# A change to a kernel

A Trainium2 kernel in raw Bass. Each change is traced through the code before it is run; then its result is given, and at the end why.

## The inputs

From the reference program:

~~~python
D_MODEL = 1024
BATCH = 1
SEQ = 1024
DEPTH = 2
CHUNK = 64
N_EVEN = (DEPTH + 1) // 2
N_ODD = DEPTH // 2
A_HEADS = 8
A_KV_HEADS = 2
A_HEAD_DIM = 64
A_WINDOW = 128
A_WIN_CHUNKS = A_WINDOW // CHUNK
ROPE_THETA = 10000.0
B_HEADS = 4
B_HEAD_DIM = 128
B_CONV = 4
NORM_EPS = 1e-6
C_WIDTH = D_MODEL
C_HEADS = 4
C_BLOCK = C_WIDTH // C_HEADS
C_CONV = 4
C_EXP = 8.0
N_GROUPS = 4
EXPERTS_PER_GROUP = 8
N_EXPERTS = N_GROUPS * EXPERTS_PER_GROUP
TOP_K_INNER = 2
D_EXPERT = 512
MOE_BLOCK = 128
DN_ALPHA = (2.0 * DEPTH) ** 0.25
DN_BETA = (8.0 * DEPTH) ** -0.25
LN_EPS = 1e-5
A_Q = A_HEADS * A_HEAD_DIM
A_KV = A_KV_HEADS * A_HEAD_DIM
B_W = B_HEADS * B_HEAD_DIM
HYB_IN = A_Q + 2 * A_KV + 4 * B_W + 2 * B_HEADS
HYB_MIX = A_Q + B_W
HYB_SPLITS = [A_Q, A_Q + A_KV, A_Q + 2 * A_KV, A_Q + 2 * A_KV + 3 * B_W,
              A_Q + 2 * A_KV + 4 * B_W, A_Q + 2 * A_KV + 4 * B_W + B_HEADS]
kernel_name = "hybrid_swa_deltanet_rglru_hmoe"
F32 = jnp.float32
~~~

The reference program's inputs, by name, type and shape:

~~~text
x: float32 [1, 1024, 1024]
positions: int32 [1, 1024]
hyb_w_in: float32 [1, 1024, 2824]
hyb_sinks: float32 [1, 8]
hyb_conv_w: float32 [1, 4, 1536]
hyb_a_log: float32 [1, 4]
hyb_dt_bias: float32 [1, 4]
hyb_norm_g: float32 [1, 128]
hyb_w_out: float32 [1, 1024, 1024]
rec_w_in: float32 [1, 1024, 2048]
rec_conv_w: float32 [1, 4, 1024]
rec_conv_b: float32 [1, 1024]
rec_w_a: float32 [1, 4, 256, 256]
rec_b_a: float32 [1, 1024]
rec_w_x: float32 [1, 4, 256, 256]
rec_b_x: float32 [1, 1024]
rec_lambda: float32 [1, 1024]
rec_w_out: float32 [1, 1024, 1024]
moe_rg_w: float32 [2, 1024, 4]
moe_rg_b: float32 [2, 4]
moe_re_w: float32 [2, 1024, 32]
moe_re_b: float32 [2, 32]
moe_w_gate: float32 [2, 32, 1024, 512]
moe_w_up: float32 [2, 32, 1024, 512]
moe_w_down: float32 [2, 32, 512, 1024]
ln_g: float32 [2, 2, 1024]
ln_b: float32 [2, 2, 1024]
~~~

## The kernel

This version passes the check below. Parts that the changes do not touch are left out, as marked.

~~~python
from contextlib import ExitStack
import numpy as np
import concourse.bass as bass
from concourse import mybir
from concourse.alu_op_type import AluOpType as ALU
ACT = mybir.ActivationFunctionType
F32 = mybir.dt.float32
F32R = mybir.dt.float32r
I32 = mybir.dt.int32
AX = mybir.AxisListType.X
P = 128
SEQ = 1024
D = 1024
NT = SEQ // P
KC = D // P
HALF = 512
A_HEADS, A_KV, A_HD = 8, 2, 64
# ... lines 18 to 20 left out
NORM_EPS, LN_EPS = 1e-6, 1e-5
ALPHA = 4.0 ** 0.25
# ... lines 23 to 25 left out
F = 512
# ... lines 27 to 35 left out
C_ID, C_UTRI, C_USTRICT, C_ONES = 0, P, 2 * P, 3 * P
# ... lines 37 to 45 left out
N_ROW = R_ROUTE + 2 * ROUTES
# ... lines 47 to 55 left out
    half = A_HD // 2
# ... lines 57 to 69 left out
    def __init__(self, eng, sem, base=0):
        self.eng, self.sem, self.base, self.n = eng, sem, base, 0
    def link(self, ins):
        self.n += 1
        ins.then_inc(self.sem, 1)
        self.eng.wait_ge(self.sem, self.base + self.n)
def program(nc, a, out):
    ctx = ExitStack()
    with ctx:
        def sb(name, shape, dt=F32, scope=ctx):
            return scope.enter_context(nc.sbuf_tensor(name, shape, dt))
        def sb_both(name, shape, scope=ctx):
# ... lines 82 to 85 left out
        def sem(name):
            stage_sems.append(nc.alloc_semaphore(name))
            return stage_sems[-1]
# ... lines 89 to 92 left out
        h_dram = nc.dram_tensor("h_rows", (SEQ, D), F32, kind="Internal").ap()
        y_dram = nc.dram_tensor("expert_rows", (2 * SEQ, D), F32, kind="Internal").ap()
        ps = ctx.enter_context(nc.psum_tensor("ps", [P, 8, HALF], F32))
        h, h_r = sb_both("h", [P, NT, D])
        hT, hT_r = sb_both("hT", [P, KC, SEQ])
        cst = sb("cst", [P, N_CONST])
        rows = sb("rows", [P, N_ROW])
        gates = sb("gates", [P, 2, NT])
# ... lines 101 to 106 left out
        for layer in range(2):
# ... lines 108 to 125 left out
        self.nc, self.a, self.sb, self.sem = nc, a, sb, sem
        self.sb_both, self.h_r, self.hT_r = sb_both, h_r, hT_r
        self.ps, self.h, self.hT, self.cst, self.rows = ps, h, hT, cst, rows
        self.gates, self.src_idx, self.dst_idx, self.ctl = gates, src_idx, dst_idx, ctl
        self.h_dram, self.y_dram = h_dram, y_dram
    def c(self, at, n=P):
        return self.cst[:, at:at + n]
# ... lines 133 to 144 left out
    nc, a, sb, sem = m.nc, m.a, m.sb, m.sem
# ... lines 146 to 148 left out
    scope = ExitStack()
# ... lines 150 to 170 left out
def project(m, qT, kT, v_tok, z, bkq, vb, vb_r, beta, g_raw):
    nc, a, sb, sem, ps, hT = m.nc, m.a, m.sb, m.sem, m.ps, m.hT
    scope = ExitStack()
    with scope:
# ... lines 175 to 189 left out
        eps = sb("eps", [P, 1], scope=scope)
# ... lines 191 to 197 left out
        proj, evac, post, fin = sem("projected"), sem("evacuated"), sem("posted"), sem("finished")
        conv, silu = sem("convolved"), sem("activated")
        s_dve, s_act, rooted = sem("proj_dve"), sem("proj_act"), sem("proj_rooted")
        x_taken, x_split, w_taken, w_split = (sem(x) for x in ("x_taken", "x_split", "w_taken", "w_split"))
        ang, trig, soft_in, soft_out, zero = sem("angle"), sem("trig"), sem("soft_in"), sem("soft_out"), sem("padded")
        PI = float(np.float32(3.1415925))
        with nc.Block() as block:
            @block.sync
            def _(sp):
                sp.dma_start(w_vs[:], a["w_vs"]).then_inc(s_wv, 16)
                for q in range(4):
                    cols = slice(2 * q * P, 2 * (q + 1) * P)
                    sp.dma_start(hT[:, :, cols], a["xT"][:, :, cols]).then_inc(s_x[q], 16)
                sp.dma_start(m.cst[:], a["cst"]).then_inc(s_in, 16)
                sp.dma_start(m.rows[:], a["rows"].partition_broadcast(P)).then_inc(s_in, 16)
                sp.dma_start(pos, a["positions"].partition_broadcast(P)).then_inc(s_in, 16)
                sp.dma_start(conv_w[:], a["conv_w"]).then_inc(s_in, 16)
                sp.dma_start(w_z[:], a["w_z"]).then_inc(s_wz, 16)
                for n in range(N_CH):
                    if n >= 2:
                        sp.wait_ge(proj, 2 * NT + n - 1)
                    sp.dma_start(w_ch[:, n % 2], a["w_ch"][n]).then_inc(s_w[n % 2], 16)
            @block.tensor
            def _(pe):
# ... lines 222 to 235 left out
                def main(n):
                    pe.wait_ge(w_split, n + 1)
                    pe.wait_ge(evac, 2 * NT if n < 2 else 2 * NT + n - 1)
                    for c in range(KC):
                        if n == 0:
                            pe.wait_ge(x_split, c + 1)
                        for u in range(2):
                            cols = slice(u * HALF, (u + 1) * HALF)
# ... lines 244 to 273 left out
            def _(act):
# ... lines 275 to 307 left out
                def root(n):
                    act.wait_ge(post, n + 1)
                    act.wait_ge(fin, n)
                    act.activation(tmp.rearrange("p (u f) -> p u f", u=2), ps[:, 4 + 2 * (n % 2):6 + 2 * (n % 2), :],
                                   ACT.Sqrt, bias=eps[:, 0:1]).then_inc(rooted, 1)
# ... lines 313 to 333 left out
            def _(v):
# ... lines 335 to 346 left out
                for k, dst in enumerate((sin, cos)):
# ... lines 348 to 355 left out
                    last = v.tensor_scalar(dst, dst, PI, -PI, ALU.min, ALU.max)
# ... lines 357 to 402 left out
                for n in range(N_CH):
                    if n >= N_QK:
# ... lines 405 to 409 left out
                        for k in range(1, CONV):
                            ins = v.scalar_tensor_tensor(acc, raw[:, n % 2, k:k + SEQ], conv_w[:, i, k:k + 1], acc,
# ... lines 412 to 420 left out
def attention(m, qT, kT, v_tok, z, inverse):
    nc, sb, sem, ps, hT = m.nc, m.sb, m.sem, m.ps, m.hT
    scope = ExitStack()
    C = P // 2
    with scope:
# ... lines 426 to 429 left out
        scored, masked, maxed, expsink, expd, normed = (sem(f"att_{x}") for x in
            ("scored", "masked", "maxed", "expsink", "exp", "normed"))
        turned, p_out, mixed, y_done = (sem(f"att_{x}") for x in ("p_turned", "p_out", "pv_done", "y_done"))
        s_dve, s_v, before = sem("att_dve"), sem("att_v_back"), sem("att_v_zero")
        raw = lambda t: ps[:, 2 * (t % 2):2 * (t % 2) + 2, :].rearrange("p b (h w) -> p (b h) w", w=P)
        with nc.Block() as block:
            @block.sync
            def _(sp):
                sp.dma_start(v_back[C:, :, :], v_tok[0:C, :, :]).then_inc(s_v, 16)
                sp.dma_start(v_back[0:C, 1:, :], v_tok[C:, 0:NT - 1, :]).then_inc(s_v, 16)
                inverse.load(sp)
                inverse.store(sp)
            @block.gpsimd
            def _(pool):
                pool.memset(v_back[0:C, 0, :], 0.0).then_inc(before, 1)
                norm_g = m.rows[:, None, R_NORM:R_NORM + P].to_broadcast([P, B_HEADS, P])
                for t in range(NT):
                    zt = z[:, t, :].rearrange("p (h w) -> p h w", w=P)
                    pool.tensor_tensor(zt, zt, norm_g, ALU.mult)
# ... lines 449 to 497 left out
            def _(v):
# ... lines 499 to 512 left out
                def normalise(t):
                    mt = mx[:, t % 3]
                    v.wait_ge(expd, t + 1)
                    steps.link(v.tensor_tensor(mt[:, 2, :], mt[:, 2, :], mt[:, 1, :], ALU.add))
                    steps.link(v.reciprocal(mt[:, 3, :], mt[:, 2, :]))
                    v.tensor_tensor(s[:, t % 3], s[:, t % 3], mt[:, 3, :, None].to_broadcast([P, A_HEADS, P]), ALU.mult
                                    ).then_inc(normed, 1)
# ... lines 520 to 526 left out
            def _(act):
                def exps(t):
# ... lines 529 to 533 left out
                    for hd in range(A_HEADS):
                        src = raw(t)[:, hd] if t else s[:, 0, hd]
                        ins = act.activation(s[:, t % 3, hd], src, ACT.Exp, scale=A_HD ** -0.5,
                                             bias=mt[:, 0, hd:hd + 1], accum_out=mt[:, 2, hd:hd + 1])
# ... lines 538 to 556 left out
SUB = 32
def delta_keys(m, bkq, kbg, kg, attnT, beta, g_raw, Gc, glast, at_dram, bt_dram, s_sys):
    nc, sb, sem, ps = m.nc, m.sb, m.sem, m.ps
    scope = ExitStack()
    H = B_HEADS
    with scope:
# ... lines 563 to 568 left out
        summed, gc_out, bg_exp, bg_out, b_turned, bt_out = (sem(f"dk_{x}") for x in
# ... lines 570 to 575 left out
        span = lambda t: slice(t * P, (t + 1) * P)
        with nc.Block() as block:
# ... lines 578 to 634 left out
            def _(pool):
                for t in range(NT):
                    j = t % 2
                    pool.wait_ge(expd, t + 1)
                    pool.tensor_tensor(decay[:, j], decay[:, j], m.cst[:, None, C_UTRI:C_UTRI + P].to_broadcast([P, H, P]),
                                       ALU.mult).then_inc(masked, 1)
                    pool.wait_ge(gexp, t + 1)
                    pool.wait_ge(kk, t + 1)
                    pool.tensor_tensor(bkq[:, 1, :, span(t)], bkq[:, 1, :, span(t)], expg[:, j], ALU.mult).then_inc(qg_out, 1)
            @block.vector
            def _(v):
# ... lines 646 to 655 left out
                for t in range(NT):
# ... lines 657 to 667 left out
                    v.tensor_tensor(bkq[:, 0, :, span(t)], both[:, :, 0, :], decay[:, j], ALU.mult).then_inc(at_out, 1)
                    v.tensor_tensor(attnT[:, :, span(t)], both[:, :, 1, :], decay[:, j], ALU.mult).then_inc(attn_out, 1)
            @block.sync
            def _(sp):
                sp.wait_ge(bt_out, 1)
                sp.dma_start(bt_dram, bT[:]).then_inc(s_sys, 16)
                for t in range(NT):
                    sp.wait_ge(at_out, t + 1)
                    for b in range(P // SUB):
                        rows = slice(SUB * b, SUB * (b + 1))
                        cols = slice(t * P + SUB * b, t * P + SUB * (b + 1))
                        sp.dma_start(at_dram[t, :, b].rearrange("h j i -> j h i"), bkq[rows, 0, :, cols]).then_inc(s_sys, 16)
class Inverse:
    def __init__(self, m, scope, at_dram, bt_dram, t_dram, s_sys, s_inv):
        sb, sem = m.sb, m.sem
# ... lines 683 to 687 left out
        self.written, self.stored = s_sys, s_inv
        self.loaded, self.ready = sem("iv_in"), sem("iv_ready")
# ... lines 690 to 693 left out
    def store(self, sp):
        for k, x in enumerate((self.T, self.A)):
            sp.wait_ge(self.ready, k + 1)
            sp.dma_start(self.t_dram[k].rearrange("t h b i c -> (t h b) i c"), x[:]).then_inc(self.stored, 16)
# ... lines 698 to 704 left out
    def eliminate(self, v, steps, j):
        rows, cols = SUB - 1 - j, j + 1
# ... lines 707 to 710 left out
        ins = v.tensor_tensor(below, below, part, ALU.subtract)
        if j < SUB - 2:
            steps.link(ins)
        else:
            ins.then_inc(self.ready, 1)
    def turn(self, v):
        v.wait_ge(self.ready, 1)
        v.tensor_copy(self.A[:], self.T[:].rearrange("p i c -> p c i")).then_inc(self.ready, 1)
# ... lines 719 to 725 left out
def delta_net(m, z, bkq, vb, kbg, kg, attnT, beta, glast, t_dram, s_inv):
    nc, sb, sem, ps, hT = m.nc, m.sb, m.sem, m.ps, m.hT
    scope = ExitStack()
    H = B_HEADS
    PAIRS = NT // 2
    with scope:
# ... lines 732 to 738 left out
        eps = sb("dn_eps", [P, 1], scope=scope)
# ... lines 740 to 742 left out
        span = lambda t: slice(t * P, (t + 1) * P)
# ... lines 744 to 751 left out
        squared, rms_out, s_dve = sem("dn_squared"), sem("dn_rms"), sem("dn_dve")
# ... lines 753 to 755 left out
        with nc.Block() as block:
            @block.gpsimd
            def _(pool):
                for x in (T, TT):
                    pool.memset(x[:], 0.0).then_inc(zero, 1)
            @block.sync
            def _(sp):
                sp.wait_ge(s_inv, 32)
                sp.wait_ge(zero, 4)
                for t in range(NT):
                    j = t % 2
                    if t >= 2:
                        sp.wait_ge(t5_out, t - 1)
                    for b in range(P // SUB):
                        at = slice(SUB * b, SUB * (b + 1))
                        for k, x in enumerate((T, TT)):
                            sp.dma_start(x[at, j, :, at], t_dram[k, t, :, b].rearrange("h i c -> i h c")).then_inc(s_t[j], 16)
                    for b in range(0, P // SUB, 2):
                        rows = slice(SUB * b, SUB * (b + 1))
                        to = slice(SUB * (b + 1), SUB * (b + 2))
                        sp.dma_start(C5[rows, j, :, to], bkq[rows, 0, :, t * P + SUB * (b + 1):t * P + SUB * (b + 2)]
                                     ).then_inc(s_t[j], 16)
                    if t >= 2:
                        sp.wait_ge(x6_mm, t - 1)
                    sp.dma_start(C6[0:P // 2, j, :, P // 2:], bkq[0:P // 2, 0, :, t * P + P // 2:(t + 1) * P]).then_inc(s_c6[j], 16)
# ... lines 781 to 866 left out
            def _(v):
                steps = Steps(v, s_dve)
                for x in (C5, C6):
                    v.memset(x[:], 0.0).then_inc(zero, 1)
                v.memset(eps[:], NORM_EPS).then_inc(zeroed, 1)
                v.memset(state[:, 0], 0.0).then_inc(s_out, 1)
                def scale(t, mm, bank_of, dst, done):
                    v.wait_ge(mm, t + 1)
                    v.tensor_tensor(dst[:, t % 2], bank(bank_of(t)), col(beta[:, t]), ALU.mult).then_inc(done, 1)
# ... lines 876 to 888 left out
                def next_state(t):
# ... lines 890 to 893 left out
                    for hd in range(H):
                        ins = v.scalar_tensor_tensor(state[:, 1 - j, hd], state[:, j, hd], glast[:, t, hd:hd + 1],
                                                     head(KV, hd), ALU.mult, ALU.add)
                    ins.then_inc(s_out, 1)
                def finish(t):
# ... lines 899 to 902 left out
                    steps.link(v.reciprocal(ms[:, j], ms[:, j]))
                    steps.link(v.tensor_tensor(o[:, j], bank(OB(t)), col(ms[:, j]), ALU.mult))
                    v.tensor_tensor(o[:, j], o[:, j], z[:, t, :].rearrange("p (h w) -> p h w", w=P), ALU.mult).then_inc(y_out, 1)
                for p in range(PAIRS + 1):
                    join, use = stages(p)
                    for t in join:
                        scale(t, x5_mm, XB, X5, x5_out)
# ... lines 910 to 915 left out
                    for t in join:
                        scale(t, x6_mm, XB, X6, x6_out)
# ... lines 918 to 926 left out
            def _(act):
                act.wait_ge(zeroed, 1)
                def copy_uw(t):
# ... lines 930 to 933 left out
                    act.activation(wT[:, j], bank(XB(t)), ACT.Copy)
                    act.activation(u[:, j], bank(TB(t)), ACT.Copy).then_inc(uw_out, 1)
                def rms(t):
# ... lines 937 to 944 left out
                    act.activation(ms[:, j], ms[:, j], ACT.Sqrt, scale=1.0 / P, bias=eps[:, 0:1]).then_inc(rms_out, 1)
                def copy_y(t):
                    act.wait_ge(y_turned, t + 1)
                    act.activation(hT[:, 4:8, span(t)], bank(YB), ACT.Copy).then_inc(y_done, 1)
# ... lines 949 to 955 left out
                        copy_y(t)
def recurrent(m, gate):
    nc, a, sb, sem, ps, hT = m.nc, m.a, m.sb, m.sem, m.ps, m.hT
    scope = ExitStack()
    with scope:
        w_ch, w_lo = m.sb_both("rw_ch", [P, 2, KC, P], scope=scope)
        w_hi = sb("rw_hi", [P, 2, KC, P], F32R, scope=scope)
        x_hi = sb("rx_hi", [P, KC, SEQ], F32R, scope=scope)
        x_lo = m.hT_r
        r, i, root, den = (m.h[:, 2 * k:2 * k + 2, :] for k in range(4))
        w_ax = sb("w_ax", [P, 2, 4, 2, 2 * P], scope=scope)
# ... lines 967 to 972 stand in the diff
        s_dve, ax_mm, ax_out, decays, scanned = sem("r_dve"), sem("ax_mm"), sem("ax_out"), sem("r_decays"), sem("scanned")
# ... lines 974 to 983 stand in the diff
            @block.sync
# ... lines 985 to 995 stand in the diff
                    j = n % 2
                    pe.wait_ge(w_split, n + 1)
                    if n >= 2:
                        pe.wait_ge(evac, n - 1)
                    for c in range(KC):
                        if n == 0:
                            pe.wait_ge(x_split, c + 1)
                        for hf in range(2):
                            cols = slice(hf * HALF, (hf + 1) * HALF)
                            mm = three(pe, ps[:, 2 * j + hf, :], (w_hi[:, j, c, :], w_lo[:, j, c, :]),
                                       (x_hi[:, c, cols], x_lo[:, c, cols]), c == 0, c == KC - 1)
                    mm.then_inc(proj, 1)
                def gates_of(c):
                    hd, q = c // 2, c % 2
                    pe.wait_ge(conv, 2 * hd + 2)
                    for x in range(2):
                        if c:
                            pe.wait_ge(ax_out, 2 * c + x - 1)
                        for hf in range(2):
                            for kt in range(2):
                                mm = pe.matmul(ps[:, 4 + 2 * x + hf, :], w_ax[:, x, hd, kt, q * P:(q + 1) * P],
                                               xr[:, 2 * hd + kt, hf * HALF:(hf + 1) * HALF], start=(kt == 0), stop=(kt == 1))
# ... lines 1018 to 1025 left out
            def _(act):
                def take_w(n):
                    act.wait_ge(s_w[n % 2], 16 * (n // 2 + 1))
                    act.activation(w_hi[:, n % 2], w_ch[:, n % 2], ACT.Copy).then_inc(w_taken, 1)
                take_w(0)
                for c in range(KC):
                    act.activation(x_hi[:, c, :], hT[:, c, :], ACT.Copy).then_inc(x_taken, 1)
                take_w(1)
                act.wait_ge(lam_in, 1)
                act.activation(rate[:, 1, :], rate[:, 1, :], ACT.Exp, scale=-1.0).then_inc(lam_exp, 1)
                act.wait_ge(zero, 1)
                for n in range(KC):
                    act.wait_ge(proj, n + 1)
                    if n >= 2:
                        act.wait_ge(conv, n - 1)
                    act.activation(raw[:, n % 2, CONV - 1:].rearrange("p (u f) -> p u f", u=2),
# ... lines 1042 to 1047 stand in the diff
                        act.wait_ge(ax_mm, 2 * c + x + 1)
                        if c >= 2:
                            act.wait_ge(scanned, c - 1)
                        act.activation(dst[:, j, :].rearrange("p (u f) -> p u f", u=2), ps[:, 4 + 2 * x:6 + 2 * x, :],
                                       ACT.Sigmoid, bias=vec[:, 5 + x, c:c + 1]).then_inc(ax_out, 1)
                    act.wait_ge(ax_out, 2 * c + 2)
                    act.activation(root[:, j, :], r[:, j, :], ACT.Tanh, scale=rate[:, 0, c:c + 1]).then_inc(tanhed, 1)
                    act.activation(r[:, j, :], r[:, j, :], ACT.Exp, scale=rate[:, 5, c:c + 1]).then_inc(decays, 1)
                    act.wait_ge(prepared, c + 1)
                    act.activation(root[:, j, :], root[:, j, :], ACT.Sqrt).then_inc(rooted, 1)
                    act.wait_ge(proj, n + 1)
# ... lines 1059 to 1065 left out
            def _(v):
                steps = Steps(v, s_dve)
# ... lines 1068 to 1072 left out
                for c in range(KC):
                    v.wait_ge(x_taken, c + 1)
                    take_low(v, x_lo[:, c, :], hT[:, c, :], x_hi[:, c, :]).then_inc(x_split, 1)
# ... lines 1076 to 1085 left out
                for n in range(KC):
# ... lines 1087 to 1090 left out
                    for k in range(1, CONV):
                        ins = v.scalar_tensor_tensor(dst, raw[:, n % 2, k:k + SEQ], vec[:, k, n:n + 1], dst,
                                                     ALU.mult, ALU.add)
                        if k < CONV - 1:
                            steps.link(ins)
                    ins.then_inc(conv, 1)
# ... lines 1097 to 1101 left out
                for c in range(KC):
                    j = c % 2
                    s, hc = root[:, j, :], den[:, j, :]
# ... lines 1105 to 1112 left out
                    v.wait_ge(rooted, c + 1)
# ... lines 1114 to 1124 left out
class LayerNorm:
    def __init__(self, m, name, scope, g_row, b_row):
        self.h, self.g_row, self.b_row = m.h, g_row, b_row
        self.stats = m.sb(f"{name}_stats", [P, 2, 17], scope=scope)
        self.eps = m.sb(f"{name}_eps", [P, 1], scope=scope)
        self.varied, self.rooted, self.scaled, self.normed, self.gained, self.ready = (
            m.sem(f"{name}_{x}") for x in ("varied", "rooted", "scaled", "normed", "gained", "ready"))
    def statistics(self, v, steps, t):
        x, st = self.h[:, t, :], self.stats[:, t % 2]
        v.bn_stats(st[:, 0:6], x[:, 0:HALF])
        steps.link(v.bn_stats(st[:, 6:12], x[:, HALF:]))
        v.bn_aggr(st[:, 12:14], st[:, 0:12]).then_inc(self.varied, 1)
    def root(self, act, t):
        st = self.stats[:, t % 2]
        act.wait_ge(self.varied, t + 1)
        act.activation(st[:, 14:15], st[:, 13:14], ACT.Sqrt, bias=self.eps[:, 0:1]).then_inc(self.rooted, 1)
    def scale(self, v, steps, t):
        st = self.stats[:, t % 2]
        v.wait_ge(self.rooted, t + 1)
        steps.link(v.reciprocal(st[:, 15:16], st[:, 14:15]))
        v.scalar_tensor_tensor(st[:, 16:17], st[:, 12:13], -1.0, st[:, 15:16], ALU.mult, ALU.mult).then_inc(self.scaled, 1)
    def normalise(self, act, t):
        x, st = self.h[:, t, :], self.stats[:, t % 2]
        act.wait_ge(self.scaled, t + 1)
        act.activation(x, x, ACT.Identity, scale=st[:, 15:16], bias=st[:, 16:17]).then_inc(self.normed, 1)
    def gain(self, v, t):
        v.wait_ge(self.normed, t + 1)
        v.tensor_tensor(self.h[:, t, :], self.h[:, t, :], self.g_row, ALU.mult).then_inc(self.gained, 1)
    def shift(self, pool, t):
        pool.wait_ge(self.gained, t + 1)
        pool.tensor_tensor(self.h[:, t, :], self.h[:, t, :], self.b_row, ALU.add).then_inc(self.ready, 1)
def out_projection(m, layer, raw, landed, y):
    nc, a, sb, sem, ps, h, hT = m.nc, m.a, m.sb, m.sem, m.ps, m.h, m.hT
    scope = ExitStack()
    n_ = lambda x: f"{x}_o{layer}"
    with scope:
        w_out, w_lo = m.sb_both(n_("w_out"), [P, KC, D], scope=scope)
        w_hi = sb(n_("w_out_hi"), [P, KC, D], F32R, scope=scope)
        y_in, y_hi, y_lo = y
        if y_hi is None:
            y_hi = sb(n_("y_hi"), [P, KC, SEQ], F32R, scope=scope)
        ln = sb(n_("ln"), [P, 2, D], scope=scope)
        norm = LayerNorm(m, n_("norm"), scope, ln[:, 0, :], ln[:, 1, :])
        ready = norm.ready
# ... lines 1169 to 1171 left out
        s_ln, proj, summed, turned, out, stored, s_dve = (sem(n_(x)) for x in
# ... lines 1173 to 1176 left out
        with nc.Block() as block:
            @block.gpsimd
            def _(pool):
                pool.wait_ge(s_ln, 16)
                for t in range(NT):
                    norm.shift(pool, t)
            @block.sync
            def _(sp):
                for q in range(4):
                    sp.dma_start(w_out[:, 2 * q:2 * q + 2, :], a["w_out"][layer][:, 2 * q:2 * q + 2, :]).then_inc(s_w[q], 16)
                sp.dma_start(ln[:], a["ln"][layer, 0].partition_broadcast(P)).then_inc(s_ln, 16)
                sp.dma_start(w_route[:], a["w_route"][layer]).then_inc(s_wr, 16)
                residual = a["x"] if layer == 0 else m.h_dram
                sp.dma_start(h[:], residual.rearrange("(t p) d -> p t d", p=P)).then_inc(s_h, 16)
                for k in range(EARLY):
                    load_piece(sp, m, layer, 0, k, raw[:, k, :], landed[k])
                for t in range(NT):
                    sp.wait_ge(ready, t + 1)
                    sp.dma_start(m.h_dram[t * P:(t + 1) * P, :], h[:, t, :]).then_inc(stored, 16)
                sp.wait_ge(stored, 16 * NT)
            @block.tensor
            def _(pe):
                def turn(t):
                    pe.wait_ge(ready, t + 1)
                    if t >= 1:
                        pe.wait_ge(out, t)
                    for c in range(KC):
                        mm = pe.transpose(ps[:, 4 + c // 4, (c % 4) * P:(c % 4 + 1) * P], h[:, t, c::KC], m.c(C_ID))
                    mm.then_inc(turned, 1)
# ... lines 1206 to 1210 left out
                for t in range(NT):
                    rows = slice(t * P, (t + 1) * P)
                    pe.wait_ge(y_split, t + 1)
                    if t >= 2:
                        pe.wait_ge(summed, t - 1)
                    for c in range(KC):
                        if t == 0:
                            pe.wait_ge(w_split, c + 1)
                        for hf in range(2):
                            cols = slice(hf * HALF, (hf + 1) * HALF)
                            mm = three(pe, ps[:, 2 * (t % 2) + hf, :], (y_hi[:, c, rows], y_lo[:, c, rows]),
                                       (w_hi[:, c, cols], w_lo[:, c, cols]), c == 0, c == KC - 1)
                    mm.then_inc(proj, 1)
# ... lines 1224 to 1233 left out
            def _(v):
                steps = Steps(v, s_dve)
                steps.link(v.memset(norm.eps[:], LN_EPS))
                for kind, n in order:
                    if kind == "y":
                        v.wait_ge(y_taken, n + 1)
                        rows = slice(n * P, (n + 1) * P)
                        take_low(v, y_lo[:, :, rows], y_in[:, :, rows], y_hi[:, :, rows]).then_inc(y_split, 1)
# ... lines 1242 to 1244 left out
                v.wait_ge(s_ln, 16)
                v.wait_ge(s_h, 16)
                for t in range(NT):
                    v.wait_ge(proj, t + 1)
                    x = h[:, t, :].rearrange("p (u f) -> p u f", u=2)
                    v.scalar_tensor_tensor(x, x, ALPHA, ps[:, 2 * (t % 2):2 * (t % 2) + 2, :], ALU.mult, ALU.add
                                           ).then_inc(summed, 1)
                    v.wait_ge(summed, t + 1)
# ... lines 1253 to 1256 left out
            def _(act):
                for kind, n in order:
                    if kind == "y":
                        rows = slice(n * P, (n + 1) * P)
                        act.activation(y_hi[:, :, rows], y_in[:, :, rows], ACT.Copy).then_inc(y_taken, 1)
                    else:
                        act.wait_ge(s_w[n // 2], 16)
                        act.activation(w_hi[:, n, :], w_out[:, n, :], ACT.Copy).then_inc(w_taken, 1)
                for t in range(NT + 1):
                    if t < NT:
                        norm.root(act, t)
                        norm.normalise(act, t)
                    if t:
                        act.wait_ge(turned, t)
                        act.activation(hT[:, :, (t - 1) * P:t * P],
                                       ps[:, 4:6, :].rearrange("p b (c w) -> p (b c) w", w=P), ACT.Copy).then_inc(out, 1)
# ... lines 1273 to 1276 left out
        src, steps = w.rearrange("e (p c) f -> p (e c) f", c=KC), KC // 2
    else:
        src, steps = w.rearrange("e (c p) f -> p (e c) f", c=FC), FC // 2
    at = (k % 2) * steps
    sp.dma_start(dst.rearrange("p (c f) -> p c f", c=steps), src[:, at:at + steps, :]).then_inc(landed, 16)
def router(m, layer):
    nc, a, sb, sem, ps, hT, cst = m.nc, m.a, m.sb, m.sem, m.ps, m.hT, m.cst
    scope = ExitStack()
    n_ = lambda x: f"{x}_r{layer}"
    with scope:
# ... lines 1287 to 1301 left out
        s_exp, exp_out, onehots, prefixed, s_dve, assigned, tabled = (sem(n_(x)) for x in
# ... lines 1303 to 1305 left out
            def _(pe):
                pe.wait_ge(onehots, 1)
                flat = both[:].rearrange("p t e -> p (t e)")
                pe.matmul(ps[:, 1, 0:NT * EXPERTS], m.c(C_USTRICT), flat, start=True, stop=True)
                pe.matmul(ps[:, 2, 0:NT * EXPERTS], m.c(C_ONES), flat, start=True, stop=True).then_inc(prefixed, 1)
                pe.wait_ge(assigned, 1)
                for x in range(2):
                    for t in range(NT):
                        mm = pe.matmul(ps[:, 3, 0:TABLE], slot[:, x, t, :], blk[:, x, t, :],
                                       start=(x + t == 0), stop=(x == 1 and t == NT - 1))
                mm.then_inc(tabled, 1)
            @block.scalar
            def _(act):
                act.wait_ge(s_exp, 1)
                act.activation(g4[:, 1], g4[:, 1], ACT.Exp).then_inc(exp_out, 1)
                act.wait_ge(s_exp, 2)
                act.activation(k[:, 5, :], k[:, 5, :], ACT.Exp).then_inc(exp_out, 1)
# ... lines 1323 to 1419 left out
def expert_blocks(m, layer, raw, landed):
    nc, a, sb, sem, ps, cst, hT = m.nc, m.a, m.sb, m.sem, m.ps, m.cst, m.hT
    scope = ExitStack()
    n_ = lambda x: f"{x}_e{layer}"
    with scope:
# ... lines 1425 to 1464 left out
        with nc.Block() as block:
# ... lines 1466 to 1527 left out
            def _(pe):
# ... lines 1529 to 1533 left out
                def into_hidden(j, p, bank, c0):
                    pe.wait_ge(split, p.number() + 1)
                    for c in range(c0, c0 + 4):
                        cols = slice((c - c0) * F, (c - c0 + 1) * F)
                        mm = three(pe, ps[:, bank, :], (x_hi[:, j, c, :], x_lo[:, j, c, :]),
                                   (w_hi[:, p.split, cols], w_lo[:, p.split, cols]), c == 0, c == KC - 1)
                    mm.then_inc(used, 1)
                def out_of_hidden(p, c0):
                    pe.wait_ge(split, p.number() + 1)
                    for c in range(c0, c0 + 2):
                        for half in range(2):
                            at = (c - c0) * D + half * HALF
                            cols = slice(at, at + HALF)
                            mm = three(pe, ps[:, 6 + half, :], (hid_hi[:, c, :], hid_lo[:, c, :]),
                                       (w_hi[:, p.split, cols], w_lo[:, p.split, cols]), c == 0, c == FC - 1)
                    mm.then_inc(used, 1)
                def turn_hidden(b):
                    pe.wait_ge(hid_out, b + 1)
                    for c in range(FC):
                        mm = pe.transpose(ps[:, 4, c * P:(c + 1) * P], hid[:, c * P:(c + 1) * P], m.c(C_ID))
# ... lines 1554 to 1580 left out
            def _(act):
                def take(p):
# ... lines 1583 to 1585 left out
                    act.activation(w_hi[:, p.split, :], ring[p.raw], ACT.Copy).then_inc(taken, 1)
                def take_x(b, j):
                    act.wait_ge(x_turned, b + 1)
                    act.activation(x_hi[:, j].rearrange("p c w -> p (c w)"), ps[:, 0:2, :].rearrange("p b f -> p (b f)"),
                                   ACT.Copy).then_inc(x_high, 1)
                def take_hidden(b):
                    act.wait_ge(h_turned, b + 1)
                    act.activation(hid_hi[:].rearrange("p c w -> p (c w)"), ps[:, 4, :], ACT.Copy).then_inc(h_high, 1)
                def copy_y(b, j, done):
                    act.wait_ge(used, done)
                    act.wait_ge(y_free, b + 1)
                    act.activation(y[:, j, :], ps[:, 6:8, :].rearrange("p b f -> p (b f)"), ACT.Copy).then_inc(y_out, 1)
# ... lines 1598 to 1645 left out
                        rest(Piece(q, j, 4))
                        rest_hidden(b - 1)
                        rest(Piece(q, j, 5))
                    rest_x(b + 1, 1 - j)
                rest_x(0, 0)
                r = every_block(v, body)
                multiply(2 * r + 1, 12 * r + 8)
                rest(Piece(r, 2, 0))
                rest_hidden(2 * r + 1)
                rest(Piece(r, 2, 1))
def combine(m, layer, out):
# ... lines 1657 to 1730 stand in the diff
            moe_w_down, ln_g, ln_b):
    def by_row(w):
        return w.reshape(P, KC, w.shape[-1])
    def tiles(w):
        return by_row(w).reshape(P, KC, -1, P).transpose(2, 0, 1, 3)
    w = hyb_w_in[0]
    q = w[:, 0:512].reshape(D, 2, 4, A_HD).transpose(0, 2, 1, 3).reshape(D, 512)
    ch = np.concatenate([q, w[:, 512:640], w[:, 768:2304]], axis=1)
    cols = lambda v: v.reshape(KC, P).T
    rec = rec_w_in[0]
    out = {
# ... lines 1742 to 1745 left out
        "rows": np.concatenate([hyb_sinks[0], hyb_a_log[0], hyb_dt_bias[0], hyb_norm_g[0],
                                moe_rg_b[0], moe_re_b[0], moe_rg_b[1], moe_re_b[1]]),
        "w_ch": tiles(ch),
        "w_vs": by_row(np.concatenate([w[:, 640:768], w[:, 2816:2824]], axis=1)),
        "w_z": by_row(w[:, 2304:2816]),
        "conv_w": hyb_conv_w[0].T.reshape(12, P, CONV).transpose(1, 0, 2),
        "w_out": np.stack([hyb_w_out[0], rec_w_out[0]]).reshape(2, KC, P, D).transpose(0, 2, 1, 3),
        "rec_w_ch": tiles(np.concatenate([rec[:, D:], rec[:, :D]], axis=1)),
        "rec_vec": np.stack([cols(v) for v in (*rec_conv_w[0], rec_conv_b[0], rec_b_a[0], rec_b_x[0], rec_lambda[0])], axis=1),
        "w_ax": np.stack([rec_w_a[0], rec_w_x[0]]).reshape(2, 4, 2, P, 2 * P).transpose(3, 0, 1, 2, 4),
        "w_route": np.concatenate([moe_rg_w, moe_re_w], axis=2).reshape(2, P, KC, ROUTES),
        "moe_w_gate": moe_w_gate,
# ... lines 1758 to 1763 stand in the diff
    from concourse import bacc
    from concourse.bass_utils import run_bass_kernel_spmd
    arrays = lay_out(**{k: np.asarray(v) for k, v in inputs.items()})
    nc = bacc.Bacc("TRN2", target_bir_lowering=False, num_devices=1)
    a = {k: nc.dram_tensor(f"in_{k}", v.shape, mybir.dt.from_np(v.dtype), kind="ExternalInput").ap() for k, v in arrays.items()}
    out = nc.dram_tensor("out", (1, SEQ, D), F32, kind="ExternalOutput").ap()
    program(nc, a, out)
    r = run_bass_kernel_spmd(nc, [{f"in_{k}": v for k, v in arrays.items()}], core_ids=[0])
    return r.results[0]["out"]
~~~

## The check

Each version is built for the chip and then run in the instruction-level simulator with its race detector on. The run must end, and the outputs must be finite and agree with the reference within bounds. A version can fail by a data race, a semaphore race, a deadlock, NaN or inf, wrong values, a read of memory that it has not written, or a refusal by the build. The simulator fills memory that was never written with NaN and refuses most reads of bytes that still belong to an earlier tile.

## Change 1, to the kernel above

~~~diff
--- before.py
+++ after.py
@@ -967,6 +967,7 @@
         vec = sb("rec_vec", [P, 8, KC], scope=scope)
         rate = sb("rate", [P, 6, KC], scope=scope)
         xr = sb("xr", [P, KC, SEQ], scope=scope)
+        ln = sb("rec_ln", [P, 2, D], scope=scope)
         raw = gate[:, 5:KC, :].rearrange("p c s -> p (c s)")[:, 0:2 * (CONV - 1 + SEQ)].rearrange("p (j s) -> p j s", j=2)
         s_vec, s_ax, s_w = sem("vec_in"), sem("ax_in"), [sem(f"rw_in{j}") for j in range(2)]
         proj, evac, conv, zero = sem("r_proj"), sem("r_evac"), sem("r_conv"), sem("r_zero")
@@ -974,10 +975,18 @@
         x_taken, x_split, w_taken, w_split = (sem(x) for x in ("rx_taken", "rx_split", "rw_taken", "rw_split"))
         lam_in, lam_exp, rate_out, rooted, prepared = (sem(x) for x in ("lam_in", "lam_exp", "rate_out", "rooted", "prepared"))
         driven, gated, tanhed = sem("r_driven"), sem("r_gated"), sem("r_tanhed")
+        s_ln, row_gained, row_shifted, row_stored = (sem(x) for x in ("rec_ln_in", "row_gained", "row_shifted", "row_stored"))
         N = 2 * KC
         with nc.Block() as block:
             @block.gpsimd
             def _(pool):
+                pool.wait_ge(proj, 1)
+                pool.wait_ge(s_ln, 16)
+                for t in range(NT):
+                    x = m.h[:, t, :]
+                    pool.tensor_tensor(x, x, ln[:, 0, :], ALU.mult).then_inc(row_gained, 1)
+                    pool.wait_ge(row_gained, t + 1)
+                    pool.tensor_tensor(x, x, ln[:, 1, :], ALU.add).then_inc(row_shifted, 1)
                 for c in range(KC):
                     pool.wait_ge(ax_out, 2 * c + 2)
                     pool.tensor_tensor(i[:, c % 2, :], i[:, c % 2, :], xr[:, c, :], ALU.mult).then_inc(driven, 1)
@@ -985,11 +994,17 @@
             def _(sp):
                 sp.dma_start(vec[:], a["rec_vec"]).then_inc(s_vec, 16)
                 for n in range(N):
+                    if n == 2:
+                        sp.dma_start(ln[:], a["ln"][0, 1].partition_broadcast(P)).then_inc(s_ln, 16)
                     if n >= 2:
                         sp.wait_ge(proj, n - 1)
                     sp.dma_start(w_ch[:, n % 2], a["rec_w_ch"][n]).then_inc(s_w[n % 2], 16)
                     if n == 3:
                         sp.dma_start(w_ax[:], a["w_ax"]).then_inc(s_ax, 16)
+                    if n == 6:
+                        for t in range(NT):
+                            sp.wait_ge(row_shifted, t + 1)
+                            sp.dma_start(m.h_dram[t * P:(t + 1) * P, :], m.h[:, t, :]).then_inc(row_stored, 16)
             @block.tensor
             def _(pe):
                 def project_chunk(n):
@@ -1042,6 +1057,7 @@
                                    ps[:, 2 * (n % 2):2 * (n % 2) + 2, :], ACT.Copy).then_inc(evac, 1)
                     take_w(n + 2)
                 act.wait_ge(rate_out, 1)
+                act.wait_ge(row_stored, 16 * NT)
                 for c in range(KC):
                     n, j = KC + c, c % 2
                     for x, dst in enumerate((r, i)):
@@ -1657,74 +1673,149 @@
     nc, a, sb, sem, ps, h, hT = m.nc, m.a, m.sb, m.sem, m.ps, m.h, m.hT
     scope = ExitStack()
     n_ = lambda x: f"{x}_c{layer}"
+    last = out is not None
     with scope:
-        ln = sb(n_("ln"), [P, 2, D], scope=scope)
-        y = sb(n_("y"), [P, 4, 2, D], scope=scope)
-        norm = LayerNorm(m, n_("norm"), scope, ln[:, 0, :], ln[:, 1, :])
-        ready = norm.ready
-        s_y = [sem(n_(f"y_in{q}")) for q in range(4)]
-        s_ln, weighted, summed, turned, copied, stored, s_dve = (sem(n_(x)) for x in
-            ("ln_in", "weighted", "summed", "turned", "ht_out", "stored", "dve"))
-        dest = m.h_dram if out is None else out[0]
+        y = sb(n_("y"), [P, NT, 2, D], scope=scope)
+        diag = sb(n_("diag"), [P, NT, 2, P], scope=scope)
+        ln = sb(n_("ln"), [P, 2, D], scope=scope) if last else None
+        ln_col = None if last else sb(n_("ln_col"), [P, 2, KC], scope=scope)
+        stats = sb(n_("stats"), [P, 2, 17], scope=scope)
+        eps = sb(n_("eps"), [P, 1], scope=scope)
+        s_y = [[sem(n_(f"y{k}_in{t}")) for k in range(2)] for t in range(NT)]
+        s_ln, spread, mixed, summed, varied, rooted, scaled, normed, high_normed = (sem(n_(x)) for x in
+            ("ln_in", "spread", "mixed", "summed", "varied", "rooted", "scaled", "normed", "high_normed"))
+        gained, ready, last_ready, turned, copied, high_out, stored, s_dve = (sem(n_(x)) for x in
+            ("gained", "ready", "last_ready", "turned", "ht_out", "high_out", "stored", "dve"))
+        LAST = NT - 1
+        span = lambda t: slice(t * P, (t + 1) * P)
+        half = lambda hf: slice(hf * HALF, (hf + 1) * HALF)
         with nc.Block() as block:
-            @block.gpsimd
-            def _(pool):
-                pool.wait_ge(s_ln, 16)
-                for t in range(NT):
-                    norm.gain(pool, t)
-                    norm.shift(pool, t)
+            if last:
+                @block.gpsimd
+                def _(pool):
+                    pool.wait_ge(s_ln, 16)
+                    for t in range(LAST):
+                        pool.wait_ge(gained, t + 1)
+                        pool.tensor_tensor(h[:, t, :], h[:, t, :], ln[:, 1, :], ALU.add).then_inc(ready, 1)
             @block.sync
             def _(sp):
-                sp.dma_start(ln[:], a["ln"][layer, 1].partition_broadcast(P)).then_inc(s_ln, 16)
-                rows = m.y_dram.rearrange("(k t p) d -> t p k d", k=2, p=P)
+                rows = m.y_dram.rearrange("(k t p) d -> t k p d", k=2, p=P)
                 for t in range(NT):
-                    if t >= 4:
-                        sp.wait_ge(summed, t - 3)
-                    sp.dma_start(y[:, t % 4], rows[t]).then_inc(s_y[t % 4], 16)
-                    if t >= 3:
-                        sp.wait_ge(ready, t - 2)
-                        sp.dma_start(dest[(t - 3) * P:(t - 2) * P, :], h[:, t - 3, :]).then_inc(stored, 16)
-                for t in range(NT - 3, NT):
-                    sp.wait_ge(ready, t + 1)
-                    sp.dma_start(dest[t * P:(t + 1) * P, :], h[:, t, :]).then_inc(stored, 16)
-                sp.wait_ge(stored, 16 * NT)
+                    for k in range(2):
+                        sp.dma_start(y[:, t, k, :], rows[t, k]).then_inc(s_y[t][k], 16)
+                    if t == 0:
+                        if last:
+                            sp.dma_start(ln[:], a["ln"][layer, 1].partition_broadcast(P)).then_inc(s_ln, 16)
+                        else:
+                            sp.dma_start(ln_col[:], a["ln_mid"]).then_inc(s_ln, 16)
+                if last:
+                    for t in range(LAST):
+                        sp.wait_ge(ready, t + 1)
+                        sp.dma_start(out[0][span(t), :], h[:, t, :]).then_inc(stored, 16)
+                    for hf in range(2):
+                        sp.wait_ge(last_ready, hf + 1)
+                        sp.dma_start(out[0][span(LAST), half(1 - hf)], h[:, LAST, half(1 - hf)]).then_inc(stored, 16)
+                    sp.wait_ge(stored, 16 * (NT + 1))
+            @block.tensor
+            def _(pe):
+                def mix(t):
+                    pe.wait_ge(spread, t + 1)
+                    for hf in range(2):
+                        if t >= 2:
+                            pe.wait_ge(summed, 2 * (t - 2) + hf + 1)
+                        for k in range(2):
+                            if hf == 0:
+                                pe.wait_ge(s_y[t][k], 16)
+                            mm = pe.matmul(ps[:, 2 * (t % 2) + hf, :], diag[:, t, k, :], y[:, t, k, half(hf)],
+                                           start=(k == 0), stop=(k == 1))
+                        mm.then_inc(mixed, 1)
+                def turn(t):
+                    pe.wait_ge(normed, t + 1)
+                    if t == LAST:
+                        pe.wait_ge(high_normed, 1)
+                    if t >= 2:
+                        pe.wait_ge(copied, t - 1)
+                    for c in range(KC):
+                        mm = pe.transpose(ps[:, 4 + 2 * (t % 2) + c // 4, (c % 4) * P:(c % 4 + 1) * P], h[:, t, c::KC], m.c(C_ID))
+                    mm.then_inc(turned, 1)
+                for t in range(NT):
+                    mix(t)
+                    if t >= 2 and not last:
+                        turn(t - 2)
+                if not last:
+                    turn(LAST - 1)
+                    turn(LAST)
             @block.vector
             def _(v):
                 steps = Steps(v, s_dve)
-                steps.link(v.memset(norm.eps[:], LN_EPS))
-                v.wait_ge(s_ln, 16)
+                link = steps.link
+                link(v.memset(eps[:], LN_EPS))
                 for t in range(NT):
-                    x = h[:, t, :]
-                    v.wait_ge(weighted, t + 1)
-                    v.wait_ge(s_y[t % 4], 16 * (t // 4 + 1))
-                    steps.link(v.scalar_tensor_tensor(x, y[:, t % 4, 0, :], m.gates[:, 0, t:t + 1], x, ALU.mult, ALU.add))
-                    v.scalar_tensor_tensor(x, y[:, t % 4, 1, :], m.gates[:, 1, t:t + 1], x, ALU.mult, ALU.add
-                                           ).then_inc(summed, 1)
-                    v.wait_ge(summed, t + 1)
-                    norm.statistics(v, steps, t)
-                    norm.scale(v, steps, t)
-            @block.tensor
-            def _(pe):
-                for t in range(NT if out is None else 0):
-                    pe.wait_ge(ready, t + 1)
-                    if t >= 2:
-                        pe.wait_ge(copied, t - 1)
-                    for c in range(KC):
-                        mm = pe.transpose(ps[:, 2 * (t % 2) + c // 4, (c % 4) * P:(c % 4 + 1) * P], h[:, t, c::KC], m.c(C_ID))
-                    mm.then_inc(turned, 1)
+                    for k in range(2):
+                        ins = v.tensor_scalar(diag[:, t, k, :], m.c(C_ID), m.gates[:, k, t:t + 1], None, ALU.mult)
+                    ins.then_inc(spread, 1)
+                def gain(t, cols=slice(0, D)):
+                    v.tensor_tensor(h[:, t, cols], h[:, t, cols], ln[:, 0, cols], ALU.mult).then_inc(gained, 1)
+                def scale_last(st):
+                    v.wait_ge(scaled, NT)
+                    v.tensor_scalar(h[:, LAST, HALF:], h[:, LAST, HALF:], st[:, 15:16], st[:, 16:17], ALU.mult, ALU.add
+                                    ).then_inc(high_normed, 1)
+                for t in range(NT):
+                    st = stats[:, t % 2]
+                    for hf in range(2):
+                        x = h[:, t, half(hf)]
+                        v.wait_ge(mixed, 2 * t + hf + 1)
+                        v.scalar_tensor_tensor(x, x, ALPHA, ps[:, 2 * (t % 2) + hf, :], ALU.mult, ALU.add).then_inc(summed, 1)
+                        v.wait_ge(summed, 2 * t + hf + 1)
+                        ins = v.bn_stats(st[:, 6 * hf:6 * hf + 6], x)
+                    link(ins)
+                    v.bn_aggr(st[:, 12:14], st[:, 0:12]).then_inc(varied, 1)
+                    if t and last:
+                        if t == 1:
+                            v.wait_ge(s_ln, 16)
+                        v.wait_ge(normed, t)
+                        gain(t - 1)
+                    v.wait_ge(rooted, t + 1)
+                    link(v.reciprocal(st[:, 15:16], st[:, 14:15]))
+                    v.scalar_tensor_tensor(st[:, 16:17], st[:, 12:13], -1.0, st[:, 15:16], ALU.mult, ALU.mult).then_inc(scaled, 1)
+                scale_last(st)
+                v.wait_ge(high_normed, 1)
+                if last:
+                    for n, cols in enumerate((half(1), half(0))):
+                        if n:
+                            v.wait_ge(normed, NT)
+                        gain(LAST, cols)
+                        v.wait_ge(gained, LAST + n + 1)
+                        v.tensor_tensor(h[:, LAST, cols], h[:, LAST, cols], ln[:, 1, cols], ALU.add).then_inc(last_ready, 1)
+                else:
+                    v.wait_ge(s_ln, 16)
+                    v.wait_ge(turned, NT)
+                    for c in range(4, KC):
+                        ins = v.tensor_scalar(hT[:, c, span(LAST)], ps[:, 7, (c - 4) * P:(c - 3) * P],
+                                              ln_col[:, 0, c:c + 1], ln_col[:, 1, c:c + 1], ALU.mult, ALU.add)
+                    ins.then_inc(high_out, 1)
             @block.scalar
             def _(act):
+                if not last:
+                    act.wait_ge(s_ln, 16)
+                def evict(t):
+                    act.wait_ge(turned, t + 1)
+                    for c in range(KC if t < LAST else 4):
+                        ins = act.activation(hT[:, c, span(t)], ps[:, 4 + 2 * (t % 2) + c // 4, (c % 4) * P:(c % 4 + 1) * P],
+                                             ACT.Identity, scale=ln_col[:, 0, c:c + 1], bias=ln_col[:, 1, c:c + 1])
+                    ins.then_inc(copied, 1)
                 for t in range(NT):
-                    act.activation(h[:, t, :], h[:, t, :], ACT.Copy, scale=ALPHA).then_inc(weighted, 1)
-                for t in range(NT + 1):
-                    if t < NT:
-                        norm.root(act, t)
-                        norm.normalise(act, t)
-                    if t and out is None:
-                        act.wait_ge(turned, t)
-                        act.activation(hT[:, :, (t - 1) * P:t * P],
-                                       ps[:, 2 * ((t - 1) % 2):2 * ((t - 1) % 2) + 2, :].rearrange("p b (c w) -> p (b c) w", w=P),
-                                       ACT.Copy).then_inc(copied, 1)
+                    st = stats[:, t % 2]
+                    act.wait_ge(varied, t + 1)
+                    act.activation(st[:, 14:15], st[:, 13:14], ACT.Sqrt, bias=eps[:, 0:1]).then_inc(rooted, 1)
+                    act.wait_ge(scaled, t + 1)
+                    cols = half(0) if t == LAST else slice(0, D)
+                    act.activation(h[:, t, cols], h[:, t, cols], ACT.Identity, scale=st[:, 15:16], bias=st[:, 16:17]
+                                   ).then_inc(normed, 1)
+                    if t and not last:
+                        evict(t - 1)
+                if not last:
+                    evict(LAST)
 def lay_out(x, positions, hyb_w_in, hyb_sinks, hyb_conv_w, hyb_a_log, hyb_dt_bias, hyb_norm_g,
             hyb_w_out, rec_w_in, rec_conv_w, rec_conv_b, rec_w_a, rec_b_a, rec_w_x, rec_b_x,
             rec_lambda, rec_w_out, moe_rg_w, moe_rg_b, moe_re_w, moe_re_b, moe_w_gate, moe_w_up,
@@ -1758,6 +1849,7 @@
         "moe_w_up": moe_w_up,
         "moe_w_down": moe_w_down,
         "ln": np.stack([ln_g, ln_b], axis=2),
+        "ln_mid": np.stack([ln_g[0, 1], ln_b[0, 1]]).reshape(2, P, KC).transpose(1, 0, 2),
     }
     return {k: np.ascontiguousarray(v) for k, v in out.items()}
 def kernel(**inputs):
~~~

### Trace

1. The hunks, in order.
- `recurrent` gains `rec_ln`, [P, 2, D] fp32, which is 8 KiB a partition.
- It gains the semaphores `s_ln`, `row_gained`, `row_shifted` and `row_stored`.
- Pool first multiplies and adds on `m.h[:, t, :]`, after `proj` ≥ 1 and `s_ln` ≥ 16.
- SP loads `ln` at n == 2 and stores eight row tiles to `m.h_dram` at n == 6.
- ScalarE waits for `row_stored` ≥ 128 before its gate loop.
- `combine` is rewritten. PE mixes through diagonal matrices in banks 0-3. Layer 0 applies gain and shift only while evicting transposes from banks 4-7 into `hT`. Layer 1 applies them to `h`, with the last tile split into halves.
- `lay_out` gains `ln_mid`.

2. Does the layer-0 split of the norm keep the values? `turn` transposes `h[:, t, c::KC]`, so partition p of chunk c holds feature p*8+c. `ln_mid` reshapes each vector to (P, KC), entry [p, c] being feature p*8+c, then transposes to [P, 2, KC]. The operands `scale=ln_col[:, 0, c:c + 1]` and `bias=ln_col[:, 1, c:c + 1]` match this. `h` itself stays ungained until `recurrent` multiplies by row 0 and adds row 1 of `a["ln"][0, 1]`, the same two vectors. The values agree.

3. Mixing. `diag[:, t, k, :]` is the identity times `m.gates[:, k, t:t + 1]`, so the two accumulating matmuls give g0*y0 + g1*y1. Then `scalar_tensor_tensor(x, x, ALPHA, ps..., mult, add)` adds ALPHA*h, which replaces the removed ScalarE scaling by ALPHA and the two VectorE adds. Both matmul operands are fp32, the output is 512 fp32, one bank, and `start=(k == 0)` opens each bank's group. The VectorE add has one PSUM input, which the Trainium skill's PSUM page allows. The y operands are waited for through `s_y[t][k]` at hf == 0, and hf == 1 follows on the same queue.

4. Banks 0-3 by number. At t=0, `mixed` reaches 1 and 2 for banks 0 and 1; VectorE waits 1, then 2. At t=2, hf=0, PE waits `summed` ≥ 1, and bank 0 has then been read; hf=1 waits 2. At t=7, banks 2 and 3 need `summed` ≥ 11 and 12, which are the t=5 reads. VectorE alone increments `summed`, in order. No overlap.

5. Statistics. Slot t%2 of `stats` is rewritten at t+2. Can `reciprocal` at t overwrite column 15 while ScalarE still normalises t-2? VectorE waits `rooted` ≥ t+1 first. That increment belongs to a ScalarE instruction behind both normalisations on a queue the Trainium skill calls strict FIFO. The removed `LayerNorm` path has the same order, and here nothing in it is shortened. Column 13 at t-2 was read before `rooted` t-1. The `eps` memset is linked ahead of the first `varied`, so ScalarE sees it.

6. Transposes, layer 0. `turn(0)` writes banks 4 and 5, `turn(1)` writes 6 and 7, and `turn(2)` waits `copied` ≥ 1, set by `evict(0)`. `turn(7)` waits `copied` ≥ 6, so `evict(5)` has left banks 6 and 7. For tile 7 ScalarE evicts c 0-3 from bank 6, while VectorE reads bank 7 after `turned` ≥ 8. Different banks, so no collision. Their `hT` chunks are 0-3 and 4-7, disjoint.

7. Can PE, ScalarE and VectorE wait in a ring? PE runs mix(0), mix(1), mix(2), turn(0), mix(3), turn(1). ScalarE at t=1 normalises tile 1, then `evict(0)` waits `turned` 1. That needs mix(2), which needs `summed` 2, from VectorE's t=0. VectorE at t=2 needs `mixed` 5, issued before turn(0), and then `rooted` 3, which comes after `evict(0)`. Every wait points backwards. At the end VectorE does `scale_last` without waiting on PE; `turn(7)` waits `normed` 8 and `high_normed` 1; ScalarE's `evict(6)` needs turn(6), which needs only `normed` 7 and `copied` 5. No ring.

8. The split last tile. ScalarE normalises columns 0-511 and VectorE columns 512-1023, both after `scaled` ≥ 8. VectorE's `bn_stats` reads of the tile lie ahead of `varied`. In layer 1, `gained` is 7 after gain(0..6); the high half makes 8 and the low half 9, and the waits are LAST+n+1 = 8 and 9. `last_ready` 1 means the high half, and SP stores `half(1 - 0)`, the high half. Before the low half VectorE waits `normed` 8. Stores: 7 + 2 = 9, and the final wait is 16*9. All agree.

9. Pool in layer 1 adds row 1 only after `gained` t+1, and `ln` is waited for by Pool and by VectorE at t == 1. In `recurrent`, Pool's add waits `row_gained` t+1 on its own product, so that in-place pair is ordered.

10. Who else touches `m.h` in `recurrent`? `r, i, root, den` are views of tiles 0-1, 2-3, 4-5 and 6-7. ScalarE writes `r`, `i` and `root` only after `row_stored` ≥ 128, when all eight DMAs have landed, counts from several DMAs being safe here because only the full total is awaited. VectorE's `den` writes sit in lines left out, 1105 to 1112 and 1114 to 1124. The printed c loop uses `root`, which ScalarE makes after that wait. Pool's later `i` products follow on its own queue and wait `ax_out`.

11. Deadlock over the row stores? SP sends the `ln` load at n == 2 before any `proj` wait. Pool needs `proj` 1 (chunk 0) and that load. SP at n == 6 has already issued `w_ch` 6 and waits only on Pool. ScalarE's first loop needs chunks up to 9, sent after the stores, and Pool does not depend on ScalarE's loop before its rows finish. `w_ax` goes out at n == 3. It proceeds.

12. `h_dram` now gets layer 0's rows in `recurrent`, and `out_projection` for layer 1 reads it in a later block. ScalarE's wait means the stores have landed by then. `combine` for layer 0 no longer stores, and layer 0's expert stage lies earlier.

13. Space in `recurrent`, in bytes a partition. `h`, `hT`, `x_hi`, `xr` and, judging by its `KC` chunks of SEQ, `gate`: 5*32768 = 163840. `w_ch` 8192, `w_hi` 8192, `w_ax` 16384, `rec_ln` 8192: 204800. `vec` 256, `rate` 192, `rows` about 864, `gates` 64: 206176. `cst` has at least 2048: 208224. The usable space is about 208 KiB, leaving about 4600. The rest of `N_CONST`, the index tiles and anything held across stages stand in lines left out, so the total cannot be closed. `combine` at layer 1 adds 64+8+8 KiB to the 64 KiB of `h` and `hT`, far below.

14. Weighing. Every traced count matches, and the values agree algebraically. The riskiest new access is Pool's in-place work on `m.h` under the gate views, closed by `act.wait_ge(row_stored, 16 * NT)`. The remaining doubts are the 8 KiB in `recurrent` and the unseen `den` lines. The forecast is a pass.

Verdict before the run: it passes the check (chance of passing: 80 in 100).

### Result

The version passed the check. It also gave the right result on a Trainium2 chip.

## Why change 1 passed

A near version failed with a semaphore race:

~~~text
SemaphoreRace: DVE (I-11096) increments semaphore 211:ready_c1 from 7 to 8 and is not ordered after SP (I-10856)'s wait for it >= 1, which can be met by Pool (I-10823) (incremented it to 1) and also by this update: on hardware the wait may pass after either.
~~~

From that version to this one:

~~~diff
--- before.py
+++ after.py
@@ -1002,5 +1002,5 @@
                     if n == 3:
                         sp.dma_start(w_ax[:], a["w_ax"]).then_inc(s_ax, 16)
-                    if n == KC:
+                    if n == 6:
                         for t in range(NT):
                             sp.wait_ge(row_shifted, t + 1)
@@ -1685,6 +1685,6 @@
         s_ln, spread, mixed, summed, varied, rooted, scaled, normed, high_normed = (sem(n_(x)) for x in
             ("ln_in", "spread", "mixed", "summed", "varied", "rooted", "scaled", "normed", "high_normed"))
-        gained, ready, turned, copied, high_out, stored, s_dve = (sem(n_(x)) for x in
-            ("gained", "ready", "turned", "ht_out", "high_out", "stored", "dve"))
+        gained, ready, last_ready, turned, copied, high_out, stored, s_dve = (sem(n_(x)) for x in
+            ("gained", "ready", "last_ready", "turned", "ht_out", "high_out", "stored", "dve"))
         LAST = NT - 1
         span = lambda t: slice(t * P, (t + 1) * P)
@@ -1714,5 +1714,5 @@
                         sp.dma_start(out[0][span(t), :], h[:, t, :]).then_inc(stored, 16)
                     for hf in range(2):
-                        sp.wait_ge(ready, NT + hf)
+                        sp.wait_ge(last_ready, hf + 1)
                         sp.dma_start(out[0][span(LAST), half(1 - hf)], h[:, LAST, half(1 - hf)]).then_inc(stored, 16)
                     sp.wait_ge(stored, 16 * (NT + 1))
@@ -1787,5 +1787,5 @@
                         gain(LAST, cols)
                         v.wait_ge(gained, LAST + n + 1)
-                        v.tensor_tensor(h[:, LAST, cols], h[:, LAST, cols], ln[:, 1, cols], ALU.add).then_inc(ready, 1)
+                        v.tensor_tensor(h[:, LAST, cols], h[:, LAST, cols], ln[:, 1, cols], ALU.add).then_inc(last_ready, 1)
                 else:
                     v.wait_ge(s_ln, 16)
~~~

The place most easily broken is layer 1's ending, where two engines finish tiles that SP stores. Pool adds the shift for tiles 0 to 6 and raises `ready`. VectorE adds it for the two halves of tile 7 and raises `last_ready`. SP waits `ready` ≥ 1 to 7, then `sp.wait_ge(last_ready, hf + 1)`. Each semaphore has one engine adding to it, so each count names a particular piece of work.

The near version let VectorE's last adds end in `.then_inc(ready, 1)` and had SP wait `ready` ≥ `NT + hf`. The message shows VectorE's update from 7 to 8 unordered after SP's wait for ≥ 1, which Pool's update to 1 also meets. VectorE's waits ahead of that update are met by VectorE, ScalarE and PE, apart from `s_ln`, whose load SP issues before its first wait on `ready`. So VectorE may add before Pool has finished, and SP's later waits could pass early and store a tile without its shift (not run). The deciding rule is that a wait must not be reachable by an increment it did not count that is ordered neither after it nor after the increments it counted. The other differing line, `n == KC` against `n == 6`, does not bear on this message.

The trace in hindsight. The forecast was right. Step 8 decided it in part: it read `last_ready` 1 and counted `gained` 8 and 9 and the nine stores correctly. It never asked whether two engines raise `ready`, the very fault of the near version; its counts alone would not show that a separate semaphore matters. Step 14 placed the main risk elsewhere, at Pool's work on `m.h`. Step 10 rested on left-out lines for the `den` writes, and step 13 on an open space total; the build and the run settle both.

To carry over. When a change moves the last items of a loop to another engine, check that the engine does not raise the semaphore that the first engine's consumer is waiting on, unless each of those waits counts its increment too, or its increment is ordered after the wait or after the increments the wait counts.
